# A change to a kernel

A Trainium2 kernel in raw Bass. Each change is traced through the code before it is run; then its result is given, and at the end why.

## The inputs

From the reference program:

~~~python
D_MODEL = 1024
BATCH = 1
SEQ = 1024
DEPTH = 1
DEC_BATCH = 8
DEC_SEQ = 8
PAST_LEN = 8192
PAGE_SIZE = 128
D_MIX = D_MODEL
D_S5 = D_MIX // 2
D_LRU = D_MIX - D_S5
S5_GROUP = 16
S5_GROUPS = D_S5 // S5_GROUP
S5_STATE = 64
LRU_HEADS = 8
LRU_HEAD_DIM = D_LRU // LRU_HEADS
CONV_W = 4
LRU_C = 8.0
N_MEM = 256
XA_HEADS = 4
XA_HEAD_DIM = D_MODEL // XA_HEADS
N_EXPERT_GROUPS = 4
EXPERTS_PER_GROUP = 8
N_EXPERTS = N_EXPERT_GROUPS * EXPERTS_PER_GROUP
TOP_K_IN_GROUP = 2
D_FF_EXPERT = D_MODEL // 4
EPS = 1e-6
kernel_name = "hymba_s5_rglru_hiermoe_step"
~~~

The reference program's inputs, by name, type and shape:

~~~text
x_prompt: float32 [1, 1024, 1024]
x_sample: float32 [8, 8, 1024]
mem_prompt: float32 [1, 256, 1024]
cache_mem_k: float32 [1, 8, 256, 4, 256]
cache_mem_v: float32 [1, 8, 256, 4, 256]
state_s5_re: float32 [1, 8, 32, 64]
state_s5_im: float32 [1, 8, 32, 64]
state_lru_h: float32 [1, 8, 512]
state_lru_conv: float32 [1, 8, 3, 512]
g_mix: float32 [1, 1024]
w_in: float32 [1, 1024, 1536]
s5_lam_re: float32 [1, 32, 64]
s5_lam_im: float32 [1, 32, 64]
s5_log_dt: float32 [1, 32]
s5_b_re: float32 [1, 32, 64, 16]
s5_b_im: float32 [1, 32, 64, 16]
s5_c_re: float32 [1, 32, 16, 64]
s5_c_im: float32 [1, 32, 16, 64]
s5_d: float32 [1, 32, 16]
s5_w_glu: float32 [1, 512, 512]
s5_b_glu: float32 [1, 512]
lru_conv_w: float32 [1, 4, 512]
lru_conv_b: float32 [1, 512]
lru_w_a: float32 [1, 8, 64, 64]
lru_b_a: float32 [1, 8, 64]
lru_w_x: float32 [1, 8, 64, 64]
lru_b_x: float32 [1, 8, 64]
lru_lam: float32 [1, 512]
w_out: float32 [1, 1024, 1024]
g_xa: float32 [1, 1024]
g_mem: float32 [1, 1024]
xa_w_q: float32 [1, 1024, 1024]
xa_w_k: float32 [1, 1024, 1024]
xa_w_v: float32 [1, 1024, 1024]
xa_w_o: float32 [1, 1024, 1024]
g_moe: float32 [1, 1024]
moe_w_group: float32 [1, 1024, 4]
moe_w_expert: float32 [1, 1024, 32]
moe_w_gate: float32 [1, 32, 1024, 256]
moe_w_up: float32 [1, 32, 1024, 256]
moe_w_down: float32 [1, 32, 256, 1024]
g_final: float32 [1024]
~~~

## The kernel

This version passes the check below. Parts that the changes do not touch are left out, as marked.

~~~python
import math
from contextlib import ExitStack
import concourse.bass as bass
from concourse import mybir
D = 1024
P = 128
KD = D // P
SEQ = 1024
NB, DS = 8, 8
TOK = SEQ + NB * DS
NT = (TOK + P - 1) // P
ROWS = [min(P, TOK - i * P) for i in range(NT)]
CHUNKS = [(0, 512), (512, 512), (1024, TOK - 1024)]
DH = 512
CT = DH // P
GRP, GC, GN = 32, 16, 64
GP = GRP // 2
L = 8
CK = SEQ // L
CS = CK + NB
# ... lines 21 to 29 left out
VECS = [("g_mix", 8), ("g_mem", 8), ("g_xa", 8), ("g_moe", 8), ("s5_b_glu", 4), ("s5_d", 4),
        ("lru_conv_w", 16), ("lru_conv_b", 4), ("lru_b_a", 4), ("lru_b_x", 4), ("lru_lam", 4),
        ("state_lru_h", 32)]
COL, _at = {}, 0
for _n, _k in VECS:
    COL[_n] = _at
# ... lines 36 to 39 left out
tp_full tp_free ta_full ta_free ma_full ma_free md_full md_free
act_own dve_own pool_own ident_ok std_ok xn_ok
dt_ok ang_ok trig_ok scal_ok bbar_ok gnat_ok g_read h_ok klag_ok wab_zero t_zero small_ok
par_ok spx_ok xc_ok gates_ok te_ok sqrt_arg sq_ok ylru_ok xc_read s_ok end_ok hs_ok ydc_ok yg_ok
kv_grp in_grp t_read gates_mm s_mm lru_ends kv_out small_out chunk_out ut_in kv_in ys5_ok
# ... lines 45 to 49 left out
def hybrid_layer(nc, I, O, W):
    f32, i32, u32 = mybir.dt.float32, mybir.dt.int32, mybir.dt.uint32
    ALU, ACT, AX = mybir.AluOpType, mybir.ActivationFunctionType, mybir.AxisListType
    MUL, ADD, SUB = ALU.mult, ALU.add, ALU.subtract
    ctx = ExitStack()
    with ctx:
        def sb(name, shape, dt=f32):
            return ctx.enter_context(nc.sbuf_tensor(name, shape, dt))
        sem = {n: ctx.enter_context(nc.semaphore(n)) for n in SEMS.split()}
        bank = [ctx.enter_context(nc.psum_tensor(f"bank{b}", [P, 512], f32)) for b in range(8)]
        ident = sb("ident", [P, P])
        par = sb("par", [P, 232])
        convst = par[:, 136:232].rearrange("p (s k c) -> p s k c", s=NB, k=3)
        rstd = sb("rstd", [P, 12])
        ssq = sb("ssq", [P, 12])
        m4sp, m8sp, spt = sb("m4sp", [P, 4]), sb("m8sp", [P, 4]), sb("spt", [P, 24])
        zero1 = sb("zero1", [P, 2])
        sp7 = sb("sp7", [P, 7, GP])
        pw = sb("pw", [P, 2, L + 1, GP])
        h0t = sb("h0t", [P, 2, NB, GP])
        fin = sb("fin", [P, 2, NB, GP])
        finp = sb("finp", [P, 2, GP])
        lh = sb("lh", [P, 1 + NB, CT])
        lc = sb("lc", [P, 1 + NB, 3, CT])
        rank_a = sb("arena", [P, 50960])
# ... lines 75 to 83 left out
        R_KT, R_V, R_HT, R_UT, R_GL, R_XL = 0, 2048, 4096, 12800, 17152, 21504
        R_H, R_G, R_WR, R_TMP = 25964, 30572, 34668, 42860
        kt, vv = reg(R_KT, KD, NM), reg(R_V, MT, D)
        ht = reg(R_HT, KD, TOK)
        ut, gl = reg(R_UT, CT, TOK), reg(R_GL, CT, TOK)
        XLW = 3 + SEQ + NB * (3 + DS)
        xl = reg(R_XL, CT, XLW)
        hmat = reg(R_H, 2, GP, L + 1, GC)
        gmat = reg(R_G, GP, 2, P)
        tmat = reg(R_G, GRP, P)
# ... lines 94 to 109 left out
        uch = reg(R_WR + 4096, GRP, CS)
        xc = reg(R_TMP + 300, CT, TOK)
        lru_w = [[reg(a + 1088 * s, TOK) for s in range(3)] for a in (R_TMP + 300 + 4352, R_KT)]
        cost, sint = reg(R_KT, GP, CK), reg(R_V, GP, CK)
        st = reg(R_XL, 2, GP, CS)
        wglu = reg(R_WR, CT, DH)
        rot1, rot2 = reg(R_UT + 1024, GH, CK), reg(R_UT + 2048, GH, CK)
        yd = reg(R_XL, CT, TOK)
        sig = [reg(R_WR + 2560 + 408 * s, 408) for s in range(2)]
        wab = reg(R_UT, 2, CT, P)
# ... lines 120 to 133 left out
        ptmp2 = sb('ptmp2', [P, 96])
        st_flat = reg(R_XL, 2 * GP * CS)
# ... lines 136 to 139 left out
        G_TP0 = tile_fills(10) + 4
        MA_Q = 8 + 36 + 24 + 16 + 12 + 24
        MA_PV = MA_Q
        MA_R = MA_PV + 16 + NB + NT
        TP_XA = G_TP0 + 8 + 2
        TP_P = TP_XA + 2 * NT
        TP_M = TP_P + 16 + 5 * NB
# ... lines 147 to 158 left out
        PV_DONE = [MA_PV + 3 * b + 5 for b in range(7)] + [MA_PV + 16 + NB]
# ... lines 160 to 199 left out
        def _(sp):
            for name, rows in VECS:
                sp.dma_start(parin[COL[name]:COL[name] + rows, :], I[name]).then_inc(sem["par_in"], 16)
            sp.dma_start(cstin[0:NB * 3 * CT, :], I["state_lru_conv"]).then_inc(sem["par_in"], 16)
            def load_x(n):
                if n >= 3:
                    sp.wait_ge(sem["tp_full"], tile_fills(n - 3))
# ... lines 207 to 227 left out
            sp.wait_ge(sem["ma_free"], 8)
            sp.dma_start(O["mem_k"].rearrange("(m p) d -> p m d", p=P), kst[:, :, :]).then_inc(sem["kv_out"], 16)
            sp.dma_start(O["mem_v"].rearrange("(m p) d -> p m d", p=P), vv[:, :, :]).then_inc(sem["kv_out"], 16)
            sp.wait_ge(sem["tp_free"], tile_fills(4) + 4)
            sp.dma_start(W["kt"], kt[:, :, :].rearrange("p k m -> p (k m)")).then_inc(sem["kv_out"], 16)
            sp.wait_ge(sem["ma_full"], 20)
            sp.dma_start(win[0][:, :, :], I["w_in"][:, 1024:1536].rearrange("(k p) n -> p k n", p=P)).then_inc(sem["win_in0"], 16)
            sp.wait_ge(sem["ma_free"], 8 + 24)
# ... lines 236 to 246 left out
            for s in range(L):
                sp.dma_start(tmat[16 * (L - 1 - s):16 * (L - s), :, 16 * s:P],
                             W["klag"].rearrange("c (g n) -> c g n", g=GRP)[:, :, 0:P - 16 * s]).then_inc(sem["t_in"], 16)
            sp.wait_ge(sem["ma_full"], 60)
            sp.dma_start(wglu[:, :, :], I["w_glu"].rearrange("(k p) n -> p k n", p=P)).then_inc(sem["glu_in"], 16)
            sp.wait_ge(sem["ta_free"], Y_TA0 + GRP)
# ... lines 253 to 259 left out
            sp.wait_ge(sem["small_ok"], 2)
# ... lines 261 to 265 left out
            sp.wait_ge(sem["small_ok"], 3)
# ... lines 267 to 269 left out
            sp.wait_ge(sem["ylru_ok"], CT)
            sp.dma_start(kt[:, :, :].rearrange("p k m -> p (k m)"), W["kt"]).then_inc(sem["kv_in"], 16)
            sp.dma_start(vv[:, :, :], O["mem_v"].rearrange("(m p) d -> p m d", p=P)).then_inc(sem["kv_in"], 16)
            sp.wait_ge(sem["ta_full"], Y_TA0 + GRP)
            sp.dma_start(wout[:, :, :], I["w_out"].rearrange("(k p) n -> p k n", p=P)).then_inc(sem["wout_in"], 16)
            sp.wait_ge(sem["ys5_ok"], 3 * CT)
            for g in range(2):
                sp.dma_start(xres[:, 4 * g:4 * g + 4, :], I["x"][512 * g:512 * g + 512, :].rearrange("(i p) d -> p i d", p=P)).then_inc(sem[f"x_res{g}"], 16)
            sp.dma_start(xres[0:ROWS[8], 8, :], I["x"][SEQ:TOK, :]).then_inc(sem["x_res2"], 16)
# ... lines 279 to 283 left out
            for b in range(NB):
# ... lines 285 to 304 left out
            sp.wait_ge(sem["ma_full"], MA_PV + 16 + NB)
            sp.wait_ge(sem["ma_free"], MA_PV + 16 + NB)
# ... lines 307 to 325 left out
            sp.dma_start(gfin[:, :], I["g_final"].to_broadcast([P, D])).then_inc(sem["gf_in"], 16)
# ... lines 327 to 341 left out
            sp.wait_ge(sem["kv_out"], 48)
        @block.gpsimd
        def _(pool):
# ... lines 345 to 351 left out
            nc.gpsimd.memset(par[:, 104:136], 0.0).then_inc(sem["ident_ok"], 1)
# ... lines 353 to 356 left out
            pool.dma_start(W["klag"].rearrange("c (g n) -> c g n", g=GRP), klag[0:16, :, :, :].rearrange("c a b n -> c (a b) n")).then_inc(sem["klag_out"], 16)
# ... lines 358 to 372 left out
            pool.wait_ge(sem["ma_full"], MA_PV + 16 + NB)
# ... lines 374 to 416 left out
        def _(pe):
# ... lines 418 to 427 left out
            nc.tensor.transpose(b[:, 136:232], cstin[0:96, :], ident[0:96, 0:96]).then_inc(sem["tp_full"], 1)
# ... lines 429 to 436 left out
                    last.then_inc(sem["tp_full"], 1)
            def memory(q):
                pe.wait_ge(sem[f"wkv_in{q % 3}"], 16 * (q // 3 + 1))
                for m in range(MT):
                    b = claim(MA, ma, "ma_free")
# ... lines 442 to 446 left out
            pe.wait_ge(sem["tp_free"], 5)
            memory(0)
            memory(1)
            for m in range(MT):
                pe.wait_ge(sem["ma_free"], 4)
                for hf in range(2):
                    b = claim(TP, tp, "tp_free")
                    for k in range(4):
                        c = (hf * 4 + k) * P
                        last = nc.tensor.transpose(b[:, k * P:k * P + P], kst[:, m, c:c + P], ident[:, :])
                    last.then_inc(sem["tp_full"], 1)
            for n in range(5, 8):
                norm_t(n)
            memory(2)
            memory(3)
            for n in range(8, NT + MT):
                norm_t(n)
            def project(g, slot, fills, chunks=range(3)):
                pe.wait_ge(sem[f"win_in{slot}"], fills * 16)
                for ci in chunks:
                    c0, w = CHUNKS[ci]
                    if g == 0:
                        pe.wait_ge(sem["tp_free"], HT_READY[ci])
                    for m in range(CT):
                        b = claim(MA, ma, "ma_free")
                        for k in range(KD):
                            last = nc.tensor.matmul(b[:, 0:w], win[slot][:, k, m * P:m * P + P], ht[:, k, c0:c0 + w], start=k == 0, stop=k == KD - 1)
                        last.then_inc(sem["ma_full"], 1)
            project(0, 0, 1)
            pe.wait_ge(sem["scal_ok"], 1)
            b = claim(TP, tp, "tp_free")
            for j in range(7):
                last = nc.tensor.transpose(b[:, j * GP:j * GP + GP], q16[0:GP, 11 + j, :], ident[0:GP, 0:GP])
            last.then_inc(sem["tp_full"], 1)
            pe.wait_ge(sem["bnat_in"], 16 * 18)
            for ri in range(2):
                b = claim(TP, tp, "tp_free")
                for j in range(4):
                    last = nc.tensor.transpose(b[:, j * P:j * P + P], craw[:, ri, j, :], ident[:, :])
                last.then_inc(sem["tp_full"], 1)
            pe.wait_ge(sem["state_in"], 32)
            b = claim(TP, tp, "tp_free")
# ... lines 489 to 495 stand in the diff
                    b = claim(TP, tp, "tp_free")
                    for j in range(4):
# ... lines 498 to 503 stand in the diff
                    b = claim(TA, ta, "ta_free")
                    for j in range(4):
                        gp = q * 4 + j
                        for ri in range(2):
                            last = nc.tensor.matmul(b[0:GC, j * P:j * P + P], bbar[64 * l:64 * l + 64, ri, gp, :],
                                                    hmat[64 * l:64 * l + 64, ri, gp, 0:L, :].rearrange("p t c -> p (t c)"), start=ri == 0, stop=ri == 1)
# ... lines 510 to 515 stand in the diff
                    for l in range(2):
                        last = nc.tensor.matmul(b[64 * l:64 * l + 64, ri * CS:ri * CS + CS], gmat[:, gp, ri, 64 * l:64 * l + 64],
                                                uch[:, 2 * gp + l, :], start=True, stop=True)
                last.then_inc(sem["ma_full"], 1)
            project(2, 0, 2, [1, 2])
            def gates(c):
                if c == 0:
                    pe.wait_ge(sem["gate_w_in"], 64)
                    pe.wait_ge(sem["xc_ok"], CT)
                for a in range(2):
                    for c0, w in CHUNKS:
                        b = claim(MA, ma, "ma_free")
                        nc.tensor.matmul(b[:, 0:w], wab[:, a, c, :], xc[:, c, c0:c0 + w], start=True, stop=True).then_inc(sem["ma_full"], 1)
            gates(0)
# ... lines 530 to 537 stand in the diff
                    nc.tensor.matmul(b[:, o:o + CS], tmat[:, g, :], uch[:, g, :], start=True, stop=False)
                    for ri in range(2):
# ... lines 540 to 546 stand in the diff
            nc.tensor.transpose(b[0:36, 0:P], lh[:, :, :].rearrange("p s c -> p (s c)"), ident[:, :])
            nc.tensor.transpose(b[0:108, P:2 * P], lc[:, :, :, :].rearrange("p s k c -> p (s k c)"), ident[:, :]).then_inc(sem["tp_full"], 1)
            pe.wait_ge(sem["end_ok"], 1)
            b = claim(TP, tp, "tp_free")
            for ri in range(2):
                nc.tensor.transpose(b[:, ri * P:ri * P + P], fin[:, ri, :, :].rearrange("p s g -> p (s g)"), ident[:, :])
            for ri in range(2):
                last = nc.tensor.transpose(b[0:GP, (2 + ri) * P:(3 + ri) * P], finp[:, ri, :], ident[:, :])
            last.then_inc(sem["tp_full"], 1)
            pe.wait_ge(sem["glu_in"], 16)
            for c in range(CT):
                pe.wait_ge(sem["yg_ok"], c + 1)
            for t0, t1 in TSPLIT:
                for m in range(CT):
                    b = claim(MA, ma, "ma_free")
                    for k in range(CT):
                        last = nc.tensor.matmul(b[:, 0:(t1 - t0) * CS], wglu[:, k, m * P:m * P + P], yd[:, k, t0 * CS:t1 * CS], start=k == 0, stop=k == CT - 1)
                    last.then_inc(sem["ma_full"], 1)
            def resid(i, lhs, w):
                if i == 0:
                    pe.wait_ge(sem[w[1]], w[2])
                for nh in range(2):
                    b = claim(MD, md, "md_free")
                    for k in range(KD):
                        last = nc.tensor.matmul(b[0:ROWS[i], :], lhs(k, i), w[0][:, k, nh * 512:nh * 512 + 512], start=k == 0, stop=k == KD - 1)
                    last.then_inc(sem["md_full"], 1)
            def norm2_t(i, done):
                pe.wait_ge(sem["xn2_ok"], done + i + 1)
                r = ROWS[i]
                for hf in range(2):
                    b = claim(TP, tp, "tp_free")
                    for k in range(4):
                        c = (hf * 4 + k) * P
                        last = nc.tensor.transpose(b[:, k * P:k * P + r], xns[i % 2][0:r, c:c + P], ident[0:r, 0:r])
                    last.then_inc(sem["tp_full"], 1)
            def query(ci):
                c0, w = CHUNKS[ci]
                for m in range(KD):
                    b = claim(MA, ma, "ma_free")
# ... lines 586 to 588 left out
            pe.wait_ge(sem["ys5_ok"], 3 * CT)
            pe.wait_ge(sem["ylru_ok"], CT)
            for i in range(NT):
                resid(i, lambda k, i: (ut if k < CT else gl)[:, k % CT, i * P:i * P + ROWS[i]], (wout, "wout_in", 16))
# ... lines 593 to 595 left out
            pe.wait_ge(sem["tp_free"], TP_XA + 8)
            query(0)
            norm2_t(8, 0)
            pe.wait_ge(sem["tp_free"], TP_XA + 16)
            query(1)
            pe.wait_ge(sem["tp_free"], TP_XA + 18)
            query(2)
            def scores(s):
                c, h = s // XH, s % XH
                if s == 0:
                    pe.wait_ge(sem["ma_free"], MA_Q)
# ... lines 607 to 623 left out
                        last.then_inc(sem["tp_full"], 1)
                return tp.n + 1
            def sample_scores(s, ktb_n):
                pe.wait_ge(sem["tp_free"], ktb_n)
                b = claim(TA, ta, "ta_free")
                q0 = SEQ + 32 * (s // 4)
# ... lines 630 to 638 left out
                last.then_inc(sem["tp_full"], 1)
                return tp.n + 1
            def sample_pv(s, pts_n):
                pe.wait_ge(sem["tp_free"], pts_n)
                b = claim(MA, ma, "ma_free")
                for k in range(KD):
                    c0 = 32 * (k // 2) + DS * (s % 4)
                    for m in range(MT):
                        last = nc.tensor.matmul(b[:, k * DS:k * DS + DS], cache[CSLOT[s]][:, 1, m, k * P:k * P + P], pts[:, m, c0:c0 + DS], start=m == 0, stop=m == MT - 1)
                last.then_inc(sem["ma_full"], 1)
            scores(0)
            for s in range(8):
# ... lines 651 to 656 left out
                    last.then_inc(sem["tp_full"], 1)
# ... lines 658 to 663 left out
                pe.wait_ge(sem["tp_free"], ptr_n)
                h = s % XH
                for d in range(2):
                    b = claim(MA, ma, "ma_free")
# ... lines 668 to 673 left out
            sample_pv(NB - 1, sample_pt(NB - 1))
            def router(i):
                if i == 0:
                    pe.wait_ge(sem["wr_in"], 32)
                pe.wait_ge(sem["tp_free"], TP_M + 2 * i + 2)
                b = claim(MA, ma, "ma_free")
# ... lines 680 to 682 left out
            pe.wait_ge(sem["ma_free"], MA_PV + 16 + NB)
# ... lines 684 to 771 left out
        def _(act):
            own = Count()
            ma, ta = Count(), Count()
            def link(ins):
                ins.then_inc(sem["act_own"], 1)
                act.wait_ge(sem["act_own"], own.next() + 1)
# ... lines 778 to 789 left out
            for hf in range(2):
                for m in range(MT):
                    drain(MA, ma, "ma_full", kst[:, m, hf * 512:hf * 512 + 512], 512, ACT.Copy, "ma_free")
            for n in range(5, 8):
                square(n)
            for hf in range(2):
                for m in range(MT):
                    drain(MA, ma, "ma_full", vv[:, m, hf * 512:hf * 512 + 512], 512, ACT.Copy, "ma_free")
# ... lines 798 to 802 left out
            nc.scalar.activation(spt[:, 4:8], spt[:, 0:4], ACT.Exp, scale=-1.0).then_inc(sem["spx_ok"], 1)
# ... lines 804 to 808 left out
            for c0, w in CHUNKS:
                for m in range(CT):
                    if c0 < SEQ:
                        drain(MA, ma, "ma_full", xl[:, m, 3 + c0:3 + c0 + w], w, ACT.Copy, "ma_free")
                    else:
                        drain(MA, ma, "ma_full", xl[:, m, 3 + SEQ:].rearrange("p (s t) -> p s t", s=NB)[:, :, 3:],
                              lambda bk: bk[:, 0:NB * DS].rearrange("p (s t) -> p s t", s=NB), ACT.Copy, "ma_free")
            for c0, w in CHUNKS:
                for m in range(CT):
                    drain(MA, ma, "ma_full", ut[:, m, :].rearrange("p (t k) -> p t k", t=L)[:, :, c0 // L:(c0 + w) // L],
                          lambda bk: bk[:, 0:w].rearrange("p (k t) -> p t k", t=L), ACT.Copy, "ma_free")
            act.wait_ge(sem["tp_full"], G_TP0 + 8)
# ... lines 821 to 828 left out
            act.wait_ge(sem["klag_out"], 16)
            def glu_gate(chunks):
                for c0, w in chunks:
                    for m in range(CT):
                        drain(MA, ma, "ma_full", gl[:, m, c0:c0 + w], w, ACT.Gelu_apprx_tanh, "ma_free")
            glu_gate(CHUNKS[0:1])
            act.wait_ge(sem["small_ok"], 1)
            for gp in range(GP):
                drain(MA, ma, "ma_full", st[:, :, gp, :], lambda bk: bk[:, 0:2 * CS].rearrange("p (r k) -> p r k", r=2), ACT.Copy, "ma_free")
            glu_gate(CHUNKS[1:])
            def lru_gates(c):
                tr, ti, ts_ = lru_w[c % 2]
                if c == 1:
                    act.wait_ge(sem["end_ok"], 1)
                if c >= 2:
                    act.wait_ge(sem["ylru_ok"], c - 1)
                for a, dst in enumerate((tr, ti)):
                    for c0, w in CHUNKS:
                        bias = par[:, COL[("lru_b_a", "lru_b_x")[a]] + c:][:, 0:1]
                        drain(MA, ma, "ma_full", dst[:, c0:c0 + w], w, ACT.Sigmoid, "ma_free", bias=bias)
                act.wait_ge(sem["ma_free"], ma.n + 1)
                link(nc.scalar.activation(ts_[:, :], tr[:, :], ACT.Tanh, scale=m4sp[:, c:c + 1]))
                nc.scalar.activation(tr[:, :], tr[:, :], ACT.Exp, scale=m8sp[:, c:c + 1]).then_inc(sem["te_ok"], 1)
            def lru_root(c):
                ts_ = lru_w[c % 2][2]
                act.wait_ge(sem["sqrt_arg"], c + 1)
                nc.scalar.activation(ts_[:, :], ts_[:, :], ACT.Sqrt, scale=-1.0).then_inc(sem["sq_ok"], 1)
            def s5_out(g0, g1):
                for g in range(g0, g1):
                    n = ta.next()
                    act.wait_ge(sem["ta_full"], n + 1)
                    nc.scalar.activation(uch[:, g, :], bank[TA[n % 2]][:, 0:CS], ACT.Copy).then_inc(sem["ta_free"], 1)
            act.wait_ge(sem["spx_ok"], 2)
            lru_gates(0)
            s5_out(0, 4)
            lru_root(0)
            s5_out(4, GRP // 2)
# ... lines 866 to 875 stand in the diff
            for j, (t0, t1) in enumerate(TSPLIT):
                for m in range(CT):
                    i = j * CT + m
                    if i >= 2:
                        act.wait_ge(sem["ys5_ok"], i - 1)
                    drain(MA, ma, "ma_full", sig[i % 2][:, 0:(t1 - t0) * CS], (t1 - t0) * CS, ACT.Sigmoid, "ma_free",
                          bias=par[:, COL["s5_b_glu"] + m:COL["s5_b_glu"] + m + 1])
            def square2(i, done, junk_):
                r = ROWS[i]
                act.wait_ge(sem["md_free"], 2 * done + 2 * i + 2)
                link(nc.scalar.activation(junk_[0:r, :], xres[0:r, i, :], ACT.Square, accum_out=ssq[0:r, i:i + 1]))
                nc.scalar.activation(rstd[0:r, i:i + 1], ssq[0:r, i:i + 1], ACT.Sqrt, scale=1.0 / D, bias=zero1[0:r, 1:2]).then_inc(sem["sq2_ok"], 1)
            for i in range(NT):
                square2(i, 0, junk2)
            for c0, w in CHUNKS:
                for m in range(KD):
                    drain(MA, ma, "ma_full", qq[:, m, c0:c0 + w], w, ACT.Copy, "ma_free")
            def exps(s):
                for j in range(2):
                    act.wait_ge(sem["mx_ok"], 2 * s + j + 1)
                    if s >= 2 and j == 0:
                        act.wait_ge(sem["tp_full"], TP_P + 2 + (7 * (s - 2) - 1 if s > 2 else 0))
                    n = ta.next()
                    for t in range(2):
                        q_ = (2 * s + j) % 4 * 2 + t
                        ins = nc.scalar.activation(prob[s % 2][:, 2 * j + t, :], bank[TA[n % 2]][:, t * NM:t * NM + NM], ACT.Exp,
                                                   scale=XD ** -0.5, bias=smx[:, q_:q_ + 1], accum_out=srs[:, q_:q_ + 1])
                        if t == 0:
                            link(ins)
                    ins.then_inc(sem["ta_free"], 1)
            def sample_out(s):
                drain(MA, ma, "ma_full", h2[:, :, SEQ + DS * s:SEQ + DS * s + DS],
                      lambda bk: bk[:, 0:KD * DS].rearrange("p (k t) -> p k t", k=KD), ACT.Copy, "ma_free")
            exps(0)
            for s in range(8):
                if s + 1 < 8:
                    exps(s + 1)
                for d in range(2):
                    drain(MA, ma, "ma_full", h2[:, 2 * (s % XH) + d, 512 * (s // XH):512 * (s // XH) + 512], 512, ACT.Copy, "ma_free")
# ... lines 915 to 920 left out
            sample_out(NB - 1)
            act.wait_ge(sem["consts_ok"], 1)
            for i in range(NT + 2):
                if i < NT:
                    square2(i, NT, junk3)
                if i >= 2:
                    drain(MA, ma, "ma_full", lg[0:ROWS[i - 2], i - 2, :], NG + NE, ACT.Copy, "ma_free")
# ... lines 928 to 976 left out
        def _(dve):
# ... lines 978 to 980 left out
            def link(*ins):
                for i in ins:
                    i.then_inc(sem["dve_own"], 1)
                    own.next()
                dve.wait_ge(sem["dve_own"], own.n + 1)
            def cmul(o, a, b, t, neg=False):
                link(V.tensor_tensor(o[0], a[0], b[0], MUL), V.tensor_tensor(t[0], a[1], b[1], MUL),
                     V.tensor_tensor(o[1], a[0], b[1], MUL), V.tensor_tensor(t[1], a[1], b[0], MUL))
                link(V.tensor_tensor(o[0], o[0], t[0], SUB), V.tensor_tensor(o[1], o[1], t[1], ADD))
            def full():
                n = tp.next()
                dve.wait_ge(sem["tp_full"], n + 1)
                return bank[TP[n % 2]]
            b = full()
            V.tensor_copy(par[:, 0:NVEC], b[:, 0:NVEC]).then_inc(sem["dve_own"], 1)
            own.next()
            V.tensor_copy(par[:, 136:232], b[:, 136:232]).then_inc(sem["tp_free"], 1)
            dve.wait_ge(sem["dve_own"], own.n + 1)
            dve.wait_ge(sem["tp_free"], 1)
            lam = par[:, COL["lru_lam"]:COL["lru_lam"] + 4]
            V.tensor_scalar(spt[:, 20:24], lam, -1.0, 0.0, MUL, ALU.max).then_inc(sem["par_ok"], 1)
            V.scalar_tensor_tensor(spt[:, 0:4], lam, -1.0, lam, MUL, ALU.max).then_inc(sem["par_ok"], 1)
# ... lines 1003 to 1007 left out
            def gain(col, r, out_cols):
                for hf in range(2):
                    b = full()
                    V.tensor_tensor(out_cols(hf), b[:, :].rearrange("p (k t) -> p k t", k=4)[:, :, 0:r],
                                    par[:, col + 4 * hf:col + 4 * hf + 4].unsqueeze(2).to_broadcast([P, 4, r]), MUL).then_inc(sem["tp_free"], 1)
            def evac(n):
                if n < MT:
                    gain(COL["g_mem"], P, lambda hf: mt_[:, 4 * hf:4 * hf + 4, n * P:n * P + P])
                else:
                    i = n - MT
                    gain(COL["g_mix"], ROWS[i], lambda hf: ht[:, 4 * hf:4 * hf + 4, i * P:i * P + ROWS[i]])
# ... lines 1019 to 1027 left out
                            V.tensor_copy(kt[:, 4 * hf:4 * hf + 4, m * P:m * P + P], b[:, :].rearrange("p (k t) -> p k t", k=4)).then_inc(sem["tp_free"], 1)
            dve.wait_ge(sem["spx_ok"], 1)
            z, s_, s2, acc = spt[:, 4:8], spt[:, 8:12], spt[:, 12:16], spt[:, 16:20]
# ... lines 1031 to 1039 left out
            link(V.tensor_tensor(acc, acc, spt[:, 20:24], ADD))
# ... lines 1041 to 1044 left out
            dtb = ptmp[0:GP, 256:258].unsqueeze(2).to_broadcast([GP, 2, GN])
# ... lines 1046 to 1070 left out
                link(V.scalar_tensor_tensor(q[16], q[15], 2.0, q[16], MUL, MUL))
                link(V.tensor_tensor(q[15], q[18], q[19], SUB))
            link(V.tensor_tensor(q[18], q[15], q[15], MUL), V.tensor_tensor(q[19], q[16], q[16], MUL))
            link(V.tensor_tensor(q[18], q[18], q[19], ADD))
            link(V.tensor_scalar(q[18], q[18], -0.5, 1.5, MUL, ADD))
            link(V.tensor_tensor(q[15], q[15], q[18], MUL))
            V.tensor_tensor(q[16], q[16], q[18], MUL).then_inc(sem["scal_ok"], 1)
            b = full()
            V.tensor_copy(sp7[:, :, :], b[:, 0:7 * GP].rearrange("p (j g) -> p j g", j=7)).then_inc(sem["tp_free"], 1)
            dve.wait_ge(sem["tp_free"], tp.n + 1)
            dve.wait_ge(sem["ma_full"], 8)
            for ri in range(2):
                b = full()
                bv = b[:, :].rearrange("p (g l c) -> p g l c", l=2, c=GC)
                link(V.tensor_copy(cnat[0:64, ri, :, :], bv[0:64, :, 0, :]))
                V.tensor_copy(cnat[64:128, ri, :, :], bv[64:128, :, 1, :]).then_inc(sem["tp_free"], 1)
            b = full()
            V.tensor_copy(h0t[:, :, :, :], b[:, 0:256].rearrange("p (r s g) -> p r s g", r=2, s=NB)).then_inc(sem["tp_free"], 1)
            dve.wait_ge(sem["tp_free"], tp.n + 1)
            link(V.memset(pw[:, 0, 0, :], 1.0), V.memset(pw[:, 1, 0, :], 0.0), V.tensor_copy(pw[:, :, 1, :], sp7[:, 0:2, :]))
            for m in (1, 2, 4):
                cmul([pw[:, r, m + 1:2 * m + 1, :] for r in range(2)], [pw[:, r, 1:m + 1, :] for r in range(2)],
                     [pw[:, r, m:m + 1, :].to_broadcast([P, m, GP]) for r in range(2)],
                     [ptmp[:, 64 * r:64 * r + 16 * m].rearrange("p (m g) -> p m g", m=m) for r in range(2)])
            dve.wait_ge(sem["bnat_in"], 16 * 18)
            cmul([bbar[:, r, :, :] for r in range(2)], [bnat[:, r, :, :] for r in range(2)],
                 [sp7[:, 2 + r, :].unsqueeze(2).to_broadcast([P, GP, GC]) for r in range(2)],
                 [hmat[:, r, :, 0, :] for r in range(2)])
            dve.wait_ge(sem["kv_out"], 48)
            for h in range(GP // GH):
                gs = slice(h * GH, h * GH + GH)
                sh = [P, GH, L + 1, GC]
                cv = [cnat[:, r, gs, :].unsqueeze(2).to_broadcast(sh) for r in range(2)]
                pv = [pw[:, r, :, gs].rearrange("p t g -> p g t").unsqueeze(3).to_broadcast(sh) for r in range(2)]
                hr, hi = hmat[:, 0, gs, :, :], hmat[:, 1, gs, :, :]
                link(V.tensor_tensor(hr, cv[0], pv[0], MUL), V.tensor_tensor(htmp[:, :, :, :], cv[1], pv[1], MUL))
                link(V.tensor_tensor(hr, hr, htmp[:, :, :, :], SUB))
                link(V.tensor_tensor(hi, cv[0], pv[1], MUL), V.tensor_tensor(htmp[:, :, :, :], cv[1], pv[0], MUL))
# ... lines 1109 to 1114 stand in the diff
                bv = [bbar[:, r, gs, :].unsqueeze(2).to_broadcast(sh) for r in range(2)]
                pv = [pw[:, r, 0:L, gs].rearrange("p t g -> p g t").unsqueeze(3).to_broadcast(sh) for r in range(2)]
                if h == 1:
                    dve.wait_ge(sem["tp_full"], G_TP0 + 4)
                gr, gi = gnat[:, 0, :, :, :], gnat[:, 1, :, :, :]
                link(V.tensor_tensor(gr, bv[0], pv[0], MUL), V.tensor_tensor(gtmp[:, :, :, :], bv[1], pv[1], MUL))
                link(V.tensor_tensor(gr, gr, gtmp[:, :, :, :], SUB))
# ... lines 1122 to 1161 stand in the diff
            sv = [st[:, r, :, CK:].rearrange("p g s -> p s g") for r in range(2)]
            w8 = [rot[r][:, 0, :].rearrange("p (s g) -> p s g", s=NB) for r in range(2)]
            cmul([fin[:, r, :, :] for r in range(2)], [h0t[:, r, :, :] for r in range(2)], a8, w8)
            link(V.tensor_tensor(fin[:, 0, :, :], fin[:, 0, :, :], sv[0], ADD), V.tensor_tensor(fin[:, 1, :, :], fin[:, 1, :, :], sv[1], ADD))
            for h in range(GP // GH):
                gs = slice(h * GH, h * GH + GH)
                s0, s1 = st[:, 0, gs, 0:CK], st[:, 1, gs, 0:CK]
                co, si = cost[:, gs, :], sint[:, gs, :]
                for sgn in (0, 1):
                    link(V.tensor_tensor(rot[0][:, :, :], s0, si, MUL), V.tensor_tensor(rot[1][:, :, :], s1, si, MUL))
                    link(V.tensor_tensor(s0, s0, co, MUL), V.tensor_tensor(s1, s1, co, MUL))
                    link(V.tensor_tensor(s0, s0, rot[1][:, :, :], (ADD, SUB)[sgn]), V.tensor_tensor(s1, s1, rot[0][:, :, :], (SUB, ADD)[sgn]))
                    if sgn == 0:
                        link(*[V.tensor_tensor_scan(st[:, r, g, 0:CK], sp7[:, 6, g:g + 1].to_broadcast([P, CK]), st[:, r, g, 0:CK], 0.0, MUL, ADD)
                               for g in range(h * GH, h * GH + GH) for r in range(2)])
            V.tensor_copy(finp[:, :, :], st[:, :, :, CK - 1]).then_inc(sem["end_ok"], 1)
            dve.wait_ge(sem["end_ok"], 1)
            link(V.tensor_copy(st[:, 0, :, CK - 1:CS - 1], h0t[:, 0, :, :].rearrange("p s g -> p g s")),
                 V.tensor_copy(st[:, 1, :, CK - 1:CS - 1], h0t[:, 1, :, :].rearrange("p s g -> p g s")))
            V.tensor_copy(spt[:, 0:1], spt[:, 0:1]).then_inc(sem["hs_ok"], 1)
            for c in range(CT):
                xcc = xc[:, c, :]
                tr, ti, ts_ = lru_w[c % 2]
                dve.wait_ge(sem["te_ok"], c + 1)
                link(V.tensor_tensor(xcc, xcc, ti[:, :], MUL), V.tensor_scalar(tr[:, :], tr[:, :], 0.5, 0.5, MUL, ADD))
                link(V.scalar_tensor_tensor(ti[:, :], ts_[:, :], -1.0, tr[:, :], ADD, MUL))
                link(V.scalar_tensor_tensor(tr[:, :], ti[:, :], 2.0, tr[:, :], ADD, MUL))
                V.scalar_tensor_tensor(ti[:, :], ts_[:, :], 1.0, tr[:, :], ADD, MUL).then_inc(sem["sqrt_arg"], 1)
                dve.wait_ge(sem["sq_ok"], c + 1)
                link(V.scalar_tensor_tensor(ts_[:, :], ts_[:, :], 2.0, tr[:, :], MUL, MUL))
                link(V.tensor_tensor(ts_[:, :], ts_[:, :], xcc, MUL))
                a0 = ti[:, SEQ:].rearrange("p (s t) -> p s t", s=NB)[:, :, 0]
                b0 = ts_[:, SEQ:].rearrange("p (s t) -> p s t", s=NB)[:, :, 0]
                hl = par[:, COL["state_lru_h"]:COL["state_lru_h"] + NB * CT].rearrange("p (s c) -> p s c", s=NB)[:, :, c]
                link(V.tensor_tensor(spt[:, 8:16], a0, hl, MUL))
                link(V.tensor_tensor(b0, b0, spt[:, 8:16], ADD), V.memset(a0, 0.0))
                link(V.tensor_tensor_scan(xcc, ti[:, :], ts_[:, :], 0.0, MUL, ADD))
                link(V.tensor_copy(lh[:, 0:1, c], xcc[:, SEQ - 1:SEQ]), V.tensor_copy(lh[:, 1:, c], xcc[:, SEQ:].rearrange("p (s t) -> p s t", s=NB)[:, :, DS - 1]))
                if c == 0:
                    dve.wait_ge(sem["ma_free"], 60)
                V.tensor_tensor(gl[:, c, :], gl[:, c, :], xcc, MUL).then_inc(sem["ylru_ok"], 1)
            V.tensor_copy(spt[:, 0:1], spt[:, 0:1]).then_inc(sem["lru_ends"], 1)
            b = full()
            link(V.tensor_copy(xl_t[0:36, 0:P], b[0:36, 0:P]))
            V.tensor_copy(xl_t[0:108, P:2 * P], b[0:108, P:2 * P]).then_inc(sem["tp_free"], 1)
            dve.wait_ge(sem["tp_free"], tp.n + 1)
            V.tensor_copy(spt[:, 0:1], spt[:, 0:1]).then_inc(sem["small_ok"], 1)
            b = full()
            link(V.tensor_copy(s5_t[:, 0:2, :], b[:, 0:2 * P].rearrange("p (j n) -> p j n", j=2)))
            V.tensor_copy(s5_t[0:GP, 2:4, :], b[0:GP, 2 * P:].rearrange("p (j n) -> p j n", j=2)).then_inc(sem["tp_free"], 1)
            dve.wait_ge(sem["tp_free"], tp.n + 1)
            V.tensor_copy(spt[:, 0:1], spt[:, 0:1]).then_inc(sem["small_ok"], 1)
            dve.wait_ge(sem["y_in"], 16)
            dve.wait_ge(sem["ut_in"], 16)
            for c in range(CT):
                V.scalar_tensor_tensor(yd[:, c, :], ut[:, c, :], par[:, COL["s5_d"] + c:COL["s5_d"] + c + 1], yd[:, c, :], MUL, ADD).then_inc(sem["ydc_ok"], 1)
            dve.wait_ge(sem["yg_ok"], CT)
            for j, (t0, t1) in enumerate(TSPLIT):
                for m in range(CT):
                    i = j * CT + m
                    dve.wait_ge(sem["ma_free"], 84 + i + 1)
# ... lines 1223 to 1238 left out
                    dve.wait_ge(sem["tp_full"], (TP_M if done else TP_XA) + 2 * (i - 1))
# ... lines 1240 to 1242 left out
            def gain2(i, col):
                gain(COL[col], ROWS[i], lambda hf: h2[:, 4 * hf:4 * hf + 4, i * P:i * P + ROWS[i]])
# ... lines 1245 to 1250 left out
            taf.n = Y_TA0 + GRP - 1
# ... lines 1252 to 1261 left out
            def shares(s, fills):
                for j in range(2):
# ... lines 1264 to 1267 left out
                    V.tensor_tensor(pj, pj, srs[:, q_:q_ + 2].unsqueeze(2).to_broadcast([P, 2, NM]), MUL).then_inc(sem["pn_ok"], 1)
# ... lines 1269 to 1272 left out
                        V.tensor_copy(ktb[:, 4 * hf:4 * hf + 4, m * P:m * P + P], b[:, :].rearrange("p (k t) -> p k t", k=4)).then_inc(sem["tp_free"], 1)
            def sample_pts():
                b = full()
                V.tensor_copy(pts[:, :, :], b[:, 0:2 * P].rearrange("p (m c) -> p m c", m=2)).then_inc(sem["tp_free"], 1)
# ... lines 1277 to 1281 left out
                                  b[:, :].rearrange("p (t m c) -> p t m c", t=2, m=2)).then_inc(sem["tp_free"], 1)
# ... lines 1283 to 1301 left out
            dve.wait_ge(sem["ma_free"], MA_R)
# ... lines 1303 to 1310 left out
            V.tensor_tensor(g8[:, :, 0:4], g8[:, :, 0:4], m8[:, :, 0:1].to_broadcast([P, NT, 4]), SUB).then_inc(sem["lg_ok"], 1)
            pen = otmp[:, :, 0, 0:4]
            link(V.tensor_tensor(pen, iota[:, 0:4].unsqueeze(1).to_broadcast([P, NT, 4]), gs_.unsqueeze(2).to_broadcast([P, NT, 4]), ALU.is_equal))
            link(V.tensor_scalar(pen, pen, 1.0, -NEG, SUB, MUL))
            link(V.tensor_tensor(le[:, :, :].rearrange("p i (g e) -> p i g e", g=NG), lg[:, :, NG:].rearrange("p i (g e) -> p i g e", g=NG),
                                 pen.unsqueeze(3).to_broadcast([P, NT, NG, NE // NG]), ADD))
# ... lines 1317 to 1323 left out
            link(V.tensor_tensor(flat(oh[:, :, :, :]), iota[:, 0:NE].unsqueeze(1).to_broadcast([P, 2 * NT, NE]),
                                 cm(4).unsqueeze(2).to_broadcast([P, 2 * NT, NE]), ALU.is_equal))
# ... lines 1326 to 1341 left out
            link(V.tensor_tensor(otmp[:, :, :, :], oh[:, :, :, :], b[:, 0:NT * NE].rearrange("p (i e) -> p i e", e=NE).unsqueeze(2).to_broadcast([P, NT, 2, NE]), MUL))
# ... lines 1343 to 1351 left out
            link(V.tensor_tensor(flat(otmp[:, :, :, :]), flat(oh[:, :, :, :]), cnt[:, 3, :].unsqueeze(1).to_broadcast([P, 2 * NT, NE]), MUL))
# ... lines 1353 to 1358 left out
            link(V.tensor_tensor(r48f, iota[:, 0:SLOTS].unsqueeze(1).to_broadcast([P, 2 * NT, SLOTS]), tile.unsqueeze(2).to_broadcast([P, 2 * NT, SLOTS]), ALU.is_equal))
            V.tensor_tensor(r48f, r48f, val[:, :, :].rearrange("p i c -> p (i c)").unsqueeze(2).to_broadcast([P, 2 * NT, SLOTS]), MUL).then_inc(sem["r48_ok"], 1)
            dve.wait_ge(sem["xn2_st0"], 80)
            dve.wait_ge(sem["xn2_st1"], 64)
            for i in range(NT):
                if i == 8:
                    dve.wait_ge(sem["md_full"], 38)
                V.tensor_tensor(ro[i % 8][:, :, :], iota[:, :].unsqueeze(1).to_broadcast([P, 2, P]),
                                rk.rearrange("p (i c) -> p i c", c=2)[:, i, :].unsqueeze(2).to_broadcast([P, 2, P]), ALU.is_equal).then_inc(sem["ro_ok"], 1)
# ... lines 1368 to 1381 left out
            link(V.tensor_tensor(ovt[0:1, :, :], cnt[0:1, 2, :].unsqueeze(1).to_broadcast([1, 16, NE]), iota[0:1, 0:16].unsqueeze(2).to_broadcast([1, 16, NE]), ALU.is_le))
# ... lines 1383 to 1385 left out
            def rows(b, done):
                for hf in range(2):
                    dve.wait_ge(*done(hf))
                    V.tensor_tensor(xgt[b % 2][:, 4 * hf:4 * hf + 4, :], bank[hf][:, :].rearrange("p (k t) -> p k t", k=4),
                                    par[:, COL["g_moe"] + 4 * hf:COL["g_moe"] + 4 * hf + 4].unsqueeze(2).to_broadcast([P, 4, P]), MUL).then_inc(*done(2 + hf))
# ... lines 1391 to 1447 left out
def kernel(**inputs):
# ... lines 1449 to 1460 left out
    I = {"x": dram_in("x", _np.concatenate([a["x_prompt"].reshape(SEQ, D), a["x_sample"].reshape(NB * DS, D)])),
# ... lines 1462 to 1466 left out
         "b": [dram_in("b_" + r, a["s5_b_" + r].reshape(GP, P, GC)).rearrange("g p c -> p g c") for r in ("re", "im")],
         "c": [dram_in("c_" + r, a["s5_c_" + r].reshape(GRP * GC, GN)) for r in ("re", "im")],
         "state_s5": [dram_in("state_s5_" + r, a["state_s5_" + r].reshape(NB * GP, P)) for r in ("re", "im")],
         "state_lru_conv": dram_in("state_lru_conv", a["state_lru_conv"].reshape(NB * 3 * CT, P)),
         "w_q": dram_in("w_q", a["xa_w_q"][0]), "w_o": dram_in("w_o", a["xa_w_o"][0]), "w_out": dram_in("w_out", a["w_out"][0]),
         "ck": dram_in("ck", a["cache_mem_k"].reshape(NB * NM, D)), "cv": dram_in("cv", a["cache_mem_v"].reshape(NB * NM, D)),
# ... lines 1473 to 1476 left out
        I[name] = dram_in(name, a[name].reshape(rows, P))
    for key, name in (("w_a", "lru_w_a"), ("w_x", "lru_w_x")):
        v = dram_in(name, a[name].reshape(CT, 2, 64, 64))
        I[key] = [v[:, h, :, :].rearrange("c i j -> i c j") for h in range(2)]
    shapes = [("y_p", (1, SEQ, D)), ("y_s", (NB, DS, D)), ("mem_k", (1, 1, NM, XH, XD)), ("mem_v", (1, 1, NM, XH, XD)),
              ("s5_re_p", (1, 1, GRP, GN)), ("s5_im_p", (1, 1, GRP, GN)), ("lru_h_p", (1, 1, DH)), ("lru_c_p", (1, 1, 3, DH)),
              ("s5_re_s", (1, NB, GRP, GN)), ("s5_im_s", (1, NB, GRP, GN)), ("lru_h_s", (1, NB, DH)), ("lru_c_s", (1, NB, 3, DH))]
    flat = {"y_p": (SEQ, D), "y_s": (NB * DS, D), "mem_k": (NM, D), "mem_v": (NM, D), "s5_re_p": (GP, P), "s5_im_p": (GP, P),
            "lru_h_p": (CT, P), "lru_c_p": (3 * CT, P), "s5_re_s": (NB * GP, P), "s5_im_s": (NB * GP, P),
            "lru_h_s": (NB * CT, P), "lru_c_s": (NB * 3 * CT, P)}
    O = {n: nc.dram_tensor("out_" + n, flat[n], f32, kind="ExternalOutput").ap() for n, _ in shapes}
    O["s5_p"], O["s5_s"] = [O["s5_re_p"], O["s5_im_p"]], [O["s5_re_s"], O["s5_im_s"]]
    W = {n: nc.dram_tensor("work_" + n, s, f32, kind="Internal").ap()
         for n, s in (("u", (DH, TOK)), ("y", (DH, TOK)), ("klag", (GC, GRP * P)), ("kt", (P, KD * NM)), ("xn", (TOK, D)), ("moe", (2 * TOK, D)))}
# ... lines 1491 to 1493 left out
~~~

## The check

Each version is built for the chip and then run in the instruction-level simulator with its race detector on. The run must end, and the outputs must be finite and agree with the reference within bounds. A version can fail by a data race, a semaphore race, a deadlock, NaN or inf, wrong values, a read of memory that it has not written, or a refusal by the build. The simulator fills memory that was never written with NaN and refuses most reads of bytes that still belong to an earlier tile.

## Change 1, to the kernel above

~~~diff
--- before.py
+++ after.py
@@ -489,7 +489,7 @@
             for ri in range(2):
                 last = nc.tensor.transpose(b[:, ri * P:ri * P + P], stin[ri], ident[:, :])
             last.then_inc(sem["tp_full"], 1)
-            project(1, 1, 1)
+            project(1, 1, 1, [0])
             for h in range(GP // GH):
                 pe.wait_ge(sem["gnat_ok"], h + 1)
                 for q in range(GH * 2 // 4):
@@ -498,6 +498,8 @@
                         gp, ri = (q * 4 + j) // 2, (q * 4 + j) % 2
                         last = nc.tensor.transpose(b[:, j * P:j * P + P], gnat[:, ri, gp, :, :].rearrange("p t c -> p (t c)"), ident[:, :])
                     last.then_inc(sem["tp_full"], 1)
+                if h == 0:
+                    project(1, 1, 1, [1, 2])
             pe.wait_ge(sem["h_ok"], 1)
             for q in range(4):
                 for l in range(2):
@@ -510,6 +512,7 @@
                     last.then_inc(sem["ta_full"], 1)
             project(2, 0, 2, [0])
             pe.wait_ge(sem["u_in"], 16 * L)
+            pe.wait_ge(sem["tp_free"], G_TP0 + 8)
             for gp in range(GP):
                 b = claim(MA, ma, "ma_free")
                 for ri in range(2):
@@ -530,8 +533,8 @@
             pe.wait_ge(sem["hs_ok"], 1)
             pe.wait_ge(sem["t_in"], 16 * L)
             for gp in range(GP):
-                if gp == GP // 2:
-                    gates(1)
+                if gp in (8, 12):
+                    gates(gp // 4 - 1)
                 for l in range(2):
                     b = claim(TA, ta, "ta_free")
                     g, o = 2 * gp + l, 0
@@ -540,7 +543,6 @@
                         last = nc.tensor.matmul(b[:, o + 1:o + CS], hmat[64 * l:64 * l + 64, ri, gp, 1:L + 1, :].rearrange("p t c -> p (t c)"),
                                                 st[64 * l:64 * l + 64, ri, gp, 0:CS - 1], start=False, stop=ri == 1)
                     last.then_inc(sem["ta_full"], 1)
-            gates(2)
             gates(3)
             pe.wait_ge(sem["lru_ends"], 1)
             b = claim(TP, tp, "tp_free")
@@ -866,10 +868,13 @@
             lru_gates(1)
             s5_out(GRP // 2, GRP // 2 + 4)
             lru_root(1)
-            s5_out(GRP // 2 + 4, GRP)
-            for c in (2, 3):
-                lru_gates(c)
-                lru_root(c)
+            s5_out(GRP // 2 + 4, GRP // 2 + 8)
+            lru_gates(2)
+            s5_out(GRP // 2 + 8, GRP - 4)
+            lru_root(2)
+            s5_out(GRP - 4, GRP)
+            lru_gates(3)
+            lru_root(3)
             for c in range(CT):
                 act.wait_ge(sem["ydc_ok"], c + 1)
                 nc.scalar.activation(yd[:, c, :], yd[:, c, :], ACT.Gelu_apprx_tanh).then_inc(sem["yg_ok"], 1)
@@ -1109,6 +1114,37 @@
                 link(V.scalar_tensor_tensor(hi.rearrange("p g t c -> p (g t c)"), hi.rearrange("p g t c -> p (g t c)"), -1.0,
                                             htmp[:, :, :, :].rearrange("p g t c -> p (g t c)"), MUL, SUB))
             V.tensor_copy(spt[:, 0:1], spt[:, 0:1]).then_inc(sem["h_ok"], 1)
+            def conv_and_phases():
+                dve.wait_ge(sem["ma_free"], 20)
+                xs = [xl[:, c, 3 + SEQ:].rearrange("p (s t) -> p s t", s=NB) for c in range(CT)]
+                for c in range(CT):
+                    link(V.memset(xl[:, c, 0:3], 0.0), V.tensor_copy(xs[c][:, :, 0:3], convst[:, :, :, c]))
+                    link(V.tensor_copy(lc[:, 0, :, c], xl[:, c, SEQ:SEQ + 3]), V.tensor_copy(lc[:, 1:, :, c], xs[c][:, :, DS:DS + 3]))
+                    xcs = xc[:, c, SEQ:].rearrange("p (s t) -> p s t", s=NB)
+                    cw = [par[:, COL["lru_conv_w"] + 4 * k + c:COL["lru_conv_w"] + 4 * k + c + 1] for k in range(4)]
+                    cb = par[:, COL["lru_conv_b"] + c:COL["lru_conv_b"] + c + 1]
+                    link(V.tensor_scalar(xc[:, c, 0:SEQ], xl[:, c, 0:SEQ], cw[0], cb, MUL, ADD),
+                         V.tensor_scalar(xcs, xs[c][:, :, 0:DS], cw[0], cb, MUL, ADD))
+                    for k in range(1, 4):
+                        a_ = V.scalar_tensor_tensor(xc[:, c, 0:SEQ], xl[:, c, k:k + SEQ], cw[k], xc[:, c, 0:SEQ], MUL, ADD)
+                        b_ = V.scalar_tensor_tensor(xcs, xs[c][:, :, k:k + DS], cw[k], xcs, MUL, ADD)
+                        link(a_, b_)
+                    V.tensor_copy(spt[:, 0:1], spt[:, 0:1]).then_inc(sem["xc_ok"], 1)
+                    dve.wait_ge(sem["xc_ok"], c + 1)
+                dve.wait_ge(sem["kv_out"], 48)
+                tab = [cost, sint]
+                ph = [ptmp2[:, 16 * r:16 * r + 16] for r in range(2)]
+                pt = [ptmp2[:, 32 + 16 * r:48 + 16 * r] for r in range(2)]
+                p2 = [ptmp2[:, 64 + 16 * r:80 + 16 * r] for r in range(2)]
+                link(V.memset(cost[:, :, 0:1], 1.0), V.memset(sint[:, :, 0:1], 0.0), V.tensor_copy(ph[0], sp7[:, 4, :]), V.tensor_copy(ph[1], sp7[:, 5, :]))
+                k = 1
+                while k < CK:
+                    w = [st_flat[:, r * 1024:r * 1024 + GP * k].rearrange("p (g k) -> p g k", g=GP) for r in range(2)]
+                    cmul([t[:, :, k:2 * k] for t in tab], [t[:, :, 0:k] for t in tab], [a.unsqueeze(2).to_broadcast([P, GP, k]) for a in ph], w)
+                    cmul(p2, ph, ph, pt)
+                    link(V.tensor_copy(ph[0], p2[0]), V.tensor_copy(ph[1], p2[1]))
+                    k *= 2
+                V.tensor_copy(spt[:, 0:1], spt[:, 0:1]).then_inc(sem["small_ok"], 1)
             for h in range(GP // GH):
                 gs = slice(h * GH, h * GH + GH)
                 sh = [P, GH, L, GC]
@@ -1122,40 +1158,12 @@
                 link(V.tensor_tensor(gi, bv[0], pv[1], MUL), V.tensor_tensor(gtmp[:, :, :, :], bv[1], pv[0], MUL))
                 V.tensor_tensor(gi, gi, gtmp[:, :, :, :], ADD).then_inc(sem["gnat_ok"], 1)
                 dve.wait_ge(sem["gnat_ok"], h + 1)
+                if h == 0:
+                    conv_and_phases()
                 for f in range(4):
                     b = full()
                     gp = h * GH + 2 * f
                     V.tensor_copy(gmat[:, gp:gp + 2, :, :].rearrange("p g r n -> p (g r n)"), b[:, :]).then_inc(sem["tp_free"], 1)
-            dve.wait_ge(sem["ma_free"], 20)
-            xs = [xl[:, c, 3 + SEQ:].rearrange("p (s t) -> p s t", s=NB) for c in range(CT)]
-            for c in range(CT):
-                link(V.memset(xl[:, c, 0:3], 0.0), V.tensor_copy(xs[c][:, :, 0:3], convst[:, :, :, c]))
-                link(V.tensor_copy(lc[:, 0, :, c], xl[:, c, SEQ:SEQ + 3]), V.tensor_copy(lc[:, 1:, :, c], xs[c][:, :, DS:DS + 3]))
-                xcs = xc[:, c, SEQ:].rearrange("p (s t) -> p s t", s=NB)
-                cw = [par[:, COL["lru_conv_w"] + 4 * k + c:COL["lru_conv_w"] + 4 * k + c + 1] for k in range(4)]
-                cb = par[:, COL["lru_conv_b"] + c:COL["lru_conv_b"] + c + 1]
-                link(V.tensor_scalar(xc[:, c, 0:SEQ], xl[:, c, 0:SEQ], cw[0], cb, MUL, ADD),
-                     V.tensor_scalar(xcs, xs[c][:, :, 0:DS], cw[0], cb, MUL, ADD))
-                for k in range(1, 4):
-                    a_ = V.scalar_tensor_tensor(xc[:, c, 0:SEQ], xl[:, c, k:k + SEQ], cw[k], xc[:, c, 0:SEQ], MUL, ADD)
-                    b_ = V.scalar_tensor_tensor(xcs, xs[c][:, :, k:k + DS], cw[k], xcs, MUL, ADD)
-                    link(a_, b_)
-                V.tensor_copy(spt[:, 0:1], spt[:, 0:1]).then_inc(sem["xc_ok"], 1)
-                dve.wait_ge(sem["xc_ok"], c + 1)
-            dve.wait_ge(sem["kv_out"], 48)
-            tab = [cost, sint]
-            ph = [ptmp2[:, 16 * r:16 * r + 16] for r in range(2)]
-            pt = [ptmp2[:, 32 + 16 * r:48 + 16 * r] for r in range(2)]
-            p2 = [ptmp2[:, 64 + 16 * r:80 + 16 * r] for r in range(2)]
-            link(V.memset(cost[:, :, 0:1], 1.0), V.memset(sint[:, :, 0:1], 0.0), V.tensor_copy(ph[0], sp7[:, 4, :]), V.tensor_copy(ph[1], sp7[:, 5, :]))
-            k = 1
-            while k < CK:
-                w = [st_flat[:, r * 1024:r * 1024 + GP * k].rearrange("p (g k) -> p g k", g=GP) for r in range(2)]
-                cmul([t[:, :, k:2 * k] for t in tab], [t[:, :, 0:k] for t in tab], [a.unsqueeze(2).to_broadcast([P, GP, k]) for a in ph], w)
-                cmul(p2, ph, ph, pt)
-                link(V.tensor_copy(ph[0], p2[0]), V.tensor_copy(ph[1], p2[1]))
-                k *= 2
-            V.tensor_copy(spt[:, 0:1], spt[:, 0:1]).then_inc(sem["small_ok"], 1)
             dve.wait_ge(sem["u_out"], 16)
             dve.wait_ge(sem["ma_free"], 52)
             a8 = [pw[:, r, L, :].unsqueeze(1).to_broadcast([P, NB, GP]) for r in range(2)]
~~~

### Trace

1. Hunks in order.
 - PE: `project(1, 1, 1)` becomes chunk 0 before the gnat transposes and chunks 1, 2 after half h == 0. It touches MA banks, win[1], ht and `ma_full`.
 - PE: `pe.wait_ge(sem["tp_free"], G_TP0 + 8)` is added before the gmat matmuls.
 - PE: gates(1) is issued at gp 8 and gates(2) at gp 12; the trailing `gates(2)` goes. It touches MA and TA banks, wab and xc.
 - ACT: `s5_out(20, 32)` and lru_gates(2), lru_root(2), lru_gates(3), lru_root(3) are re-interleaved.
 - DVE: the conv and cos/sin block becomes `conv_and_phases`, called inside the gnat loop at h == 0, before gmat is evacuated. It touches xl, xc, lc, cost, sint, st_flat, ptmp2, `xc_ok` and `small_ok`.

2. Order of MA fills. memory() gives 8 and project(0) gives 12, so 20. project(1) is now 4 + 8, reaching 32. project(2,[0]) reaches 36, the gmat matmuls 52, project(2,[1,2]) 60. ACT drains ut by `for c0, w in CHUNKS` with m inside, so chunk 0 takes the first four, then chunks 1 and 2. The sequence in the MA stream is the same, so `ma_free` 8+24, 52 and 60 and `ma_full` 20 and 60 keep their meaning.

3. Can DVE and PE block each other at h == 0? DVE finishes gnat half 0, raises `gnat_ok` to 1 and enters the conv. PE passes `gnat_ok` 1 and has four fills (GH is 8, since the four-step f loop steps gp by two). `TP[n % 2]` shows two banks: fills 0 and 1 go out, and the third claim waits for an evacuation that DVE makes only after `conv_and_phases`. Inside that function DVE waits for `ma_free` 20, which is project(0) drained; PE issued it long before, and ACT drains it without touching TP. `kv_out` 48 was already waited on before the hmat loop, and `xc_ok` is DVE's own. DVE therefore leaves the function, evacuates four times, PE completes fills 2 and 3, then issues project(1,[1,2]). No cycle forms.

4. Half h == 1. DVE waits `tp_full` G_TP0 + 4, which is four gnat fills of half 0; DVE has itself consumed all four by then. gnat is rewritten after those transposes complete. PE meanwhile runs eight MA fills, which ACT drains into ut with no DVE wait shown. Then `gnat_ok` 2, four more fills, evacuated at once. ACT reaches `tp_full` G_TP0 + 8 after its ut drains. The chain is open-ended, not circular.

5. Does the early conv overwrite something still live? First xc: R_TMP + 300 = 43160, length 4 × 1088 = 4352, up to 47512. uch runs from 34668 + 4096 = 38764 to 43116, below xc. If win[1] is the second 4096 elements of R_WR, it ends at 42860, also below; its layout lines are left out. bbar is read by half 1 and by the TA matmuls. In the old order DVE started the conv with no wait on those TA matmuls, so a bbar under xc, cost or sint would already have been an unordered pair that the detector reports.

6. The same question for gnat and its scratch, whose declarations are left out. PE reads gnat half 0 while DVE now writes xc, cost (0 to 2048), sint (2048 to 4096) and st_flat (21504 to 23552 used). The old order would have hidden an overlap here. A printed clue: ACT waits `tp_full` G_TP0 + 8 just before the left-out lines that end at `klag_out`, and `klag_out` precedes the gl drains. That fits klag and gnat sharing gl's region, 17152 to 21504, away from all four. It is a clue, not a proof; gtmp is harmless in any case, being rewritten before each read on the same queue.

7. st_flat over xl. The phases write scratch at R_XL, where xl lives. All conv reads of xl are closed by `link(a_, b_)` and by `dve.wait_ge(sem["xc_ok"], c + 1)`; the lc copies are linked too. ACT's writes of xl precede `ma_free` 20. ACT's next write there is the st drain, behind `small_ok` 1, which the function's last copy raises after the final cmul links. Each step of the doubling is linked: k = 1 writes column 1, k = 8 columns 8 to 15, k = 64 columns 64 to 127, with w of 16 × 64 = 1024 per part. Its inputs sp7 4 and 5, convst and par predate the call.

8. gmat readiness. Formerly `small_ok` came after the gmat copies; now it comes before half of them even start. So would PE read gmat early? The new wait on `tp_free` G_TP0 + 8 counts eight evacuations: G_TP0 holds the tile fills plus four (sp7, two craw, state), then eight gnat fills. The increment sits on each copy to gmat, so it fires on completion. No later TP fill can supply that count, since the next one comes after `lru_ends`. Closed.

9. cost and sint over kt and vv. The DMAs out are behind `kv_out` 48; kt was written by DVE, vv by ACT and read by DMA. No printed PE read of kt or vv falls in this window. lru_w[1] still waits `end_ok`.

10. Gates against ACT. `gp // 4 - 1` gives 1 at gp 8 and 2 at gp 12, that is after 16 and 24 TA fills. ACT does s5_out up to 16, gates 1, up to 24 in two pieces, gates 2, 28, root 2, 32, gates 3. The positions match exactly, so PE's six MA claims never wait on an ACT that waits for a later TA fill. `project` and the TA banks are not crossed.

11. DVE's side of that. lru_gates(2) waits `ylru_ok` 1: DVE trip c = 0 needs `te_ok` 1, `sq_ok` 1 and `ma_free` 60, all earlier. lru_root(2) waits `sqrt_arg` 3: trip 2 needs `te_ok` 3, raised just before. lru_gates(3) waits `ylru_ok` 2, from trip 1 with `sq_ok` 2. None needs TA fills past 28.

12. Buffers in the gates. gates(2) reads xc column 2, which DVE changes only after `te_ok` 3, after `act.wait_ge(sem["ma_free"], ma.n + 1)` and so after the matmuls. lru_w[0] is rewritten after `ylru_ok` 1, which is raised by the multiply following the linked scan. wab at R_UT is unchanged until ut is reloaded; gates(3) still follows the TA fills, so that left-out reload faces the same last reader. PSUM: ACT drains and PE writes remain paired through claim, as the Trainium skill asks for semaphores per bank.

13. Same-engine hazards at the new call's seams: the last gnat add is awaited through `gnat_ok` before the call, and the evacuations after it read PSUM only. The final copy to spt has no near reader. Operands are the same instructions as before, so legality is unchanged.

14. Weighing: no printed line yields a fault. The riskiest new access is DVE's writing of xc and the tables while PE still transposes gnat half 0; its placement is unseen, and the ACT wait on G_TP0 + 8 suggests it is clear. The early `small_ok` is closed by the added `tp_free` wait. The forecast is a pass, with a data race as the remaining risk.

Verdict before the run: it passes the check (chance of passing: 80 in 100).

### Result

The version passed the check.

## Why change 1 passed

A near version failed with a data race:

~~~text
RaceCondition: Single-core race (core 0)
READ(arena) without proper synchronization with prior op WRITE(arena) which is DVE instruction #343, but this READ is only synchronized with DVE instructions through #342.
Prior Instruction I-5448 : DVE TensorCopy wait:S[tp_full]>=38 out=[dt.float32@arena_set+33644:[[50960, 128], [1, 512]]] in=[dt.float32@bank1_set:[[512, 128], [1, 512]]]  update:S[tp_free]++1
[cut]
~~~

From that version to this one:

~~~diff
--- before.py
+++ after.py
@@ -513,4 +513,5 @@
             project(2, 0, 2, [0])
             pe.wait_ge(sem["u_in"], 16 * L)
+            pe.wait_ge(sem["tp_free"], G_TP0 + 8)
             for gp in range(GP):
                 b = claim(MA, ma, "ma_free")
~~~

The weak spot is `gmat`. `conv_and_phases` runs at `h == 0` before any `tensor_copy(gmat...)`, so its final `small_ok` increment now precedes all eight copies. Before the change that increment followed them: ACT's `small_ok` wait preceded the first `st` drain, and PE's later claims of `MA` banks on `ma_free` likely carried that order to the later `gmat` reads.

What remains without the added line is likely the `TP` bank reuse. With two banks, the claim for the eighth gnat fill waits for the sixth copy, so copies seven and eight are not ordered before PE's matmuls.

The near version's message fits. `arena_set+33644` is `R_G` + 3072, and 3072 / 256 gives gp 12, written at h = 1, f = 2: the seventh copy. It waits `tp_full` 38, so `G_TP0 + 8` is 39. The READ was synchronized only through DVE #342, one short of #343. The reader's line is cut; likely it is the `gmat[:, gp, ri, ...]` matmul.

The only differing line, `pe.wait_ge(sem["tp_free"], G_TP0 + 8)`, waits for all eight copies through the semaphore their own completion raises. The rule comes from the code and the message: a cross-engine read must be ordered after the write's completion, here by a wait that the copies' own increments satisfy. The PSUM page's rule that engine-attached updates fire on completion supports it.

On a chip. No chip run of this version is shown, and a pass in the simulator leaves that open.

The trace in hindsight. The forecast was right, and step 8 decided it: it named the early `small_ok` and the added wait that replaces it.

Step 8 has one phrase that understates, "before half of them even start": the call stands before the f loop of h = 0, so `small_ok` precedes the start of all eight copies. Step 8 also did not find that bank reuse already covers the first six.

Steps 5 and 6 rested on left-out declarations of `bbar`, `win` and gnat; step 6 called its placement a clue. Step 6 is also false in calling `gtmp` "harmless in any case": half 1 now writes `gtmp` and gnat after `xc`, `cost` and `sint` are computed, so an overlap would destroy those results, and only the left-out declarations exclude it. The pass settles these placements for the simulator. Step 12's `wab` reload is also unprinted, and the same pass covers it.

To carry over. When a block that ends in a semaphore increment moves ahead of copies it used to follow, list every read which that increment ordered, even through a third engine, and check that a wait counting the last copy now stands before them.
